# A change to a kernel

A Trainium2 kernel in Tile for eight cores. Each change is traced through the code before it is run; then its result is given, and at the end why.

## The reference

~~~python
import jax, jax.numpy as jnp
from jax import lax
import numpy as np
D_MODEL = 1024
BATCH = 1
SEQ = 512
DEPTH = 2
N_MIXERS = 2
RMS_EPS = 1e-6
GM_CHUNK = 128
GM_WIDTH = 2 * D_MODEL
GM_GROUPS = 8
GM_GROUP_DIM = GM_WIDTH // GM_GROUPS
RET_QK_DIM = 256
RET_HEADS = D_MODEL // RET_QK_DIM
RET_V_DIM = 2 * D_MODEL // RET_HEADS
RET_CHUNK = 128
ROPE_BASE = 10000.0
D_FF = 4 * D_MODEL
N_A = (DEPTH + 1) // 2
N_B = DEPTH // 2
kernel_name = "hybrid_gmlp_retention_trunk"
def rmsnorm(x, g):
    xf = x.astype(jnp.float32)
    y = xf * lax.rsqrt(jnp.mean(xf * xf, axis=-1, keepdims=True) + RMS_EPS)
    return (y * g.astype(jnp.float32)).astype(x.dtype)
def chunked_spatial_gating(xn, w_in, b_in, v_norm_g, w_s, b_s, w_out):
    B, S, _ = xn.shape
    nc = S // GM_CHUNK
    z = jax.nn.gelu(xn @ w_in + b_in)
    u, v = jnp.split(z, 2, axis=-1)
    v = rmsnorm(v, v_norm_g)
    v = v.reshape(B, nc, GM_CHUNK, GM_GROUPS, GM_GROUP_DIM)
    causal = jnp.tril(jnp.ones((GM_CHUNK, GM_CHUNK), dtype=bool))
    w = jnp.where(causal[None], w_s, 0.0)
    s = jnp.einsum('gts,bnsgc->bntgc', w, v) + b_s.T[:, :, None]
    s = s.reshape(B, S, GM_WIDTH)
    return (u * s) @ w_out
def rotary(t, cos, sin):
    t1, t2 = jnp.split(t, 2, axis=-1)
    return jnp.concatenate([t1 * cos - t2 * sin, t2 * cos + t1 * sin], axis=-1)
def retention(xn, w_in, head_norm_g, w_out):
    B, S, _ = xn.shape
    H, dk, dv, C = RET_HEADS, RET_QK_DIM, RET_V_DIM, RET_CHUNK
    nc = S // C
    f32 = jnp.float32
    proj = xn @ w_in
    q, k, v, g = jnp.split(proj, [H * dk, 2 * H * dk, 2 * H * dk + H * dv], axis=-1)
    q = q.reshape(B, S, H, dk).astype(f32)
    k = k.reshape(B, S, H, dk).astype(f32) * (dk ** -0.5)
    v = v.reshape(B, S, H, dv).astype(f32)
    pos = jnp.arange(S, dtype=f32)
    inv_freq = 1.0 / (ROPE_BASE ** jnp.linspace(0.0, 1.0, dk // 2, dtype=f32))
    ang = pos[:, None] * inv_freq[None, :]
    cos = jnp.cos(ang)[None, :, None, :]
    sin = jnp.sin(ang)[None, :, None, :]
    q = rotary(q, cos, sin)
    k = rotary(k, cos, sin)
    log_gamma = jnp.log(1.0 - 2.0 ** (-5.0 - jnp.arange(H, dtype=f32)))
    idx = jnp.arange(C, dtype=f32)
    diff = idx[:, None] - idx[None, :]
    inner_decay = jnp.where(diff >= 0, jnp.exp(log_gamma[:, None, None] * jnp.maximum(diff, 0.0)), 0.0)
    query_decay = jnp.exp(log_gamma[:, None] * (idx + 1.0))[None, :, :, None]
    key_decay = jnp.exp(log_gamma[:, None] * (C - 1.0 - idx))[None, :, :, None]
    chunk_decay = jnp.exp(log_gamma * C)[None, :, None, None]
    def to_chunks(t):
        return t.reshape(B, nc, C, H, t.shape[-1]).transpose(1, 0, 3, 2, 4)
    def step(state, qkv):
        qi, ki, vi = qkv
        scores = jnp.einsum('bhik,bhjk->bhij', qi, ki) * inner_decay
        o = jnp.einsum('bhij,bhjv->bhiv', scores, vi)
        o = o + jnp.einsum('bhik,bhkv->bhiv', qi * query_decay, state)
        state = state * chunk_decay + jnp.einsum('bhjk,bhjv->bhkv', ki * key_decay, vi)
        return state, o
    state0 = jnp.zeros((B, H, dk, dv), f32)
    _, o = lax.scan(step, state0, (to_chunks(q), to_chunks(k), to_chunks(v)))
    o = o.transpose(1, 0, 3, 2, 4).reshape(B, S, H, dv)
    o = rmsnorm(o, head_norm_g.reshape(H, dv)).reshape(B, S, H * dv)
    o = (o * jax.nn.silu(g.astype(f32))).astype(xn.dtype)
    return o @ w_out
def squared_relu_mlp(h, w1, w2):
    a = jax.nn.relu(h @ w1)
    return (a * a) @ w2
def setup_float32(seed: int = 0) -> dict:
    key = jax.random.key(0)
    ks = jax.random.split(key, 16)
    f32 = jnp.float32
    nrm = lambda k, shape, scale: jax.random.normal(k, shape, f32) * scale
    return {
        "x": nrm(ks[0], (BATCH, SEQ, D_MODEL), 1.0),
        "norm_mix_g": 1.0 + nrm(ks[1], (DEPTH, D_MODEL), 0.02),
        "norm_ffn_g": 1.0 + nrm(ks[2], (DEPTH, D_MODEL), 0.02),
        "a_w_in": nrm(ks[3], (N_A, D_MODEL, 2 * GM_WIDTH), D_MODEL ** -0.5),
        "a_b_in": nrm(ks[4], (N_A, 2 * GM_WIDTH), 0.02),
        "a_v_norm_g": 1.0 + nrm(ks[5], (N_A, GM_WIDTH), 0.02),
        "a_w_s": nrm(ks[6], (N_A, GM_GROUPS, GM_CHUNK, GM_CHUNK), GM_CHUNK ** -0.5),
        "a_b_s": 1.0 + nrm(ks[7], (N_A, GM_GROUPS, GM_CHUNK), 0.02),
        "a_w_out": nrm(ks[8], (N_A, GM_WIDTH, D_MODEL), GM_WIDTH ** -0.5),
        "b_w_in": nrm(ks[9], (N_B, D_MODEL, 2 * RET_HEADS * (RET_QK_DIM + RET_V_DIM)), D_MODEL ** -0.5),
        "b_head_norm_g": 1.0 + nrm(ks[10], (N_B, RET_HEADS * RET_V_DIM), 0.02),
        "b_w_out": nrm(ks[11], (N_B, RET_HEADS * RET_V_DIM, D_MODEL), (RET_HEADS * RET_V_DIM) ** -0.5),
        "mlp_w1": nrm(ks[12], (DEPTH, D_MODEL, D_FF), D_MODEL ** -0.5),
        "mlp_w2": nrm(ks[13], (DEPTH, D_FF, D_MODEL), D_FF ** -0.5),
        "final_norm_g": 1.0 + nrm(ks[14], (D_MODEL,), 0.02),
    }
def reference_float32(x, norm_mix_g, norm_ffn_g, a_w_in, a_b_in, a_v_norm_g, a_w_s, a_b_s, a_w_out,
              b_w_in, b_head_norm_g, b_w_out, mlp_w1, mlp_w2, final_norm_g):
    for i in range(DEPTH):
        h = rmsnorm(x, norm_mix_g[i])
        j = i // N_MIXERS
        if i % N_MIXERS == 0:
            h = chunked_spatial_gating(h, a_w_in[j], a_b_in[j], a_v_norm_g[j], a_w_s[j], a_b_s[j], a_w_out[j])
        else:
            h = retention(h, b_w_in[j], b_head_norm_g[j], b_w_out[j])
        x = x + h
        h = rmsnorm(x, norm_ffn_g[i])
        x = x + squared_relu_mlp(h, mlp_w1[i], mlp_w2[i])
    return rmsnorm(x, final_norm_g)
_drawn_inputs = setup_float32
def setup_float32(seed=0):
    import zlib
    import numpy as np
    out = dict(_drawn_inputs(seed))
    spreads = {}
    factors = {'a_b_in': 2.947,
     'a_v_norm_g': 16.573,
     'a_b_s': 18.127,
     'b_head_norm_g': 147.601,
     'final_norm_g': 23.462,
     'norm_ffn_g': 4.578}
    for name, (base, spread) in spreads.items():
        noise = np.random.default_rng([zlib.crc32(name.encode()), seed]).standard_normal(out[name].shape)
        drawn = base * np.exp(spread * noise) if base else spread * noise
        out[name] = __import__('jax').numpy.asarray(drawn.astype(out[name].dtype))
    for name, factor in factors.items():
        out[name] = (out[name] * factor).astype(out[name].dtype)
    return out
def setup_inputs():
    return {k: jnp.asarray(v).astype(jnp.bfloat16) for k, v in setup_float32(0).items()}
def reference(**inputs):
    out = reference_float32(**{k: v.astype(jnp.float32) for k, v in inputs.items()})
    return jax.tree.map(lambda v: v.astype(jnp.bfloat16), out)
~~~

## The kernel

This version passes the check below. Parts that the changes do not touch are left out, as marked.

~~~python
import numpy as np
import concourse.bass as bass
from concourse import mybir
from concourse import replica_groups as rg
G = [list(range(8))]
AF = mybir.ActivationFunctionType
ALU = mybir.AluOpType
AX = mybir.AxisListType
BF = mybir.dt.bfloat16
F32 = mybir.dt.float32
EPS = 1e-6
def input_shard_spec():
    c8 = ("core_a", "core_b", "hbm")
    return {
        "a_w_s": (None, c8, None, None),
        "a_b_s": (None, c8, None),
        "a_w_out": (None, c8, None),
        "b_w_out": (None, c8, None),
        "mlp_w1": (None, None, c8),
# ... lines 20 to 25 stand in the diff
    return np.asarray(a, np.float32).astype(ml_dtypes.bfloat16)
def _consts():
    f = np.float32
    inv = (1.0 / (f(10000.0) ** np.linspace(0.0, 1.0, 128, dtype=f))).astype(f)
    ang = np.arange(512, dtype=f)[:, None] * inv[None, :]
    cs = np.stack([np.cos(ang).T, np.sin(ang).T])
    lg = np.log(1.0 - 2.0 ** (-5.0 - np.arange(4, dtype=np.float64)))
    d = np.arange(512)[None, :] - np.arange(128)[:, None]
# ... lines 34 to 51 stand in the diff
    mm = nc.tensor.matmul
    V, S, P = nc.vector, nc.scalar, nc.gpsimd
    E = mybir.EngineType
    with tc.sbuf_pool(name="w", bufs=1) as wp, tc.sbuf_pool(name="act", bufs=1) as ap, \
            tc.sbuf_pool(name="rot", bufs=2) as rp, \
            tc.psum_pool(name="ps", bufs=6) as pp, tc.psum_pool(name="pss", bufs=2) as pq, \
            tc.manual_schedule(engines={E.PE, E.DVE, E.Activation, E.Pool, E.SP}):
        def ld(shape, src, name, dt=BF, eng=None, tag=None):
            t = wp.tile(shape, dt, name=name, tag=tag or name)
            (eng or nc.sync).dma_start(out=t[:], in_=src)
            return t
        def wld(src, name, tag=None):
            return ld([128, src.shape[0] // 128, src.shape[1]], src.rearrange("(k p) f -> p k f", p=128), name, tag=tag)
        x_d = ins["x"]
        aw = ins["a_w_in"][0]
        bw = ins["b_w_in"][0]
        xt = [None] * 4
        def ldx(c):
            xt[c] = ld([128, 1024], x_d[0, c * 128:(c + 1) * 128, :], f"xt{c}", tag=f"xt{c}")
# ... lines 71 to 79 stand in the diff
        mhalf = wp.tile([128, 4], F32, name="mhalf")
        V.memset(mhalf[:], -0.5)
        onesb = wp.tile([128, 128], BF, name="onesb")
        V.memset(onesb[:], 1.0)
        onesf = wp.tile([128, 128], F32, name="onesf")
        V.memset(onesf[:], 1.0)
        actw = wp.tile([128, 2], F32, name="actw")
        S.activation(actw[:], mhalf[:, 0:2], AF.Gelu_apprx_tanh)
        wv = wp.tile([128, 8, 256], BF, name="wv", tag="wv")
        for q in range(2):
            nc.sync.dma_start(out=wv[:, 4 * q:4 * q + 4, :], in_=aw[q * 512:(q + 1) * 512, bass.ds(pa + 2048, 256)].rearrange("(k p) f -> p k f", p=128))
        nc.sync.dma_start(out=grow[32:34, :], in_=ins["a_b_in"][0, bass.ds(pa, 256)].rearrange("(k p) -> k p", p=128))
        nc.sync.dma_start(out=grow[34:36, :], in_=ins["b_head_norm_g"][0].rearrange("(k p) -> k p", p=128))
        bvb = ld([128, 256], ins["a_b_in"][0, bass.ds(pa + 2048, 256)].partition_broadcast(128), "bvb")
        ldx(2)
        ldx(3)
        wu = wld(aw[:, bass.ds(pa, 256)], "wu", tag="wu")
        ws = ld([128, 128], ins["a_w_s"][0, 0], "ws")
        tri = ld([128, 128], tri_d[:, :], "tri")
        gvb = ld([128, 256], ins["a_v_norm_g"][0].partition_broadcast(128), "gvb")
        bs = ld([1, 128], ins["a_b_s"][0], "bs")
        xo = wp.tile([64, 1024], BF, name="xo")
        for h in range(2):
            nc.sync.dma_start(out=xo[h * 32:(h + 1) * 32, :], in_=x_d[0, bass.ds(ptk + h * 256, 32), :])
        pend = []
        def wpend(src, name, tag=None, parts=2):
            kn = src.shape[0] // 128
            t = wp.tile([128, kn, src.shape[1]], BF, name=name, tag=tag or name)
            r = src.rearrange("(k p) f -> p k f", p=128)
            st = kn // parts
            for q in range(parts):
# ... lines 111 to 113 left out
                pend.append(go)
            return t
        def load(n=1):
            for _ in range(n):
                if pend:
                    pend.pop(0)()
        wo = wld(ins["a_w_out"][0], "wo", tag="wo")
        w1, w2 = [None, None], [None, None]
        w1[0] = wpend(ins["mlp_w1"][0], "w1_0", parts=4)
        w2[0] = wpend(ins["mlp_w2"][0], "w2_0", parts=4)
        def mmps():
            return pp.tile([128, 512], F32, name="mmps")
        def smps():
            return pq.tile([128, 512], F32, name="smps")
        def bt(t):
            return t.unsqueeze(1).to_broadcast([128, 32, 8])
        def bb(t):
            return t.unsqueeze(2).to_broadcast([128, 32, 8])
        def two(t):
            return t.rearrange("p (b t) -> p b t", b=2)
        def buf_(shape, name, dt=BF):
            return ap.tile(shape, dt, name=name)
        gat = [[buf_([128, 256, 8], f"gat{i}{h}") for h in range(2)] for i in range(2)]
        gat.append(gat[0])
        rcv = [[buf_([128, 8, 256], f"rcv{i}{h}") for h in range(2)] for i in range(2)]
        rcv = rcv + rcv
        gvs = [buf_([128, 8, 2], f"gvs{h}", F32) for h in range(2)]
# ... lines 141 to 150 stand in the diff
                s = next(sems)
                inc = cc.remote_dma_broadcast_einops(dst, src, remote_sem=s, repeat="R p f -> S p R f")
                cc.wait_inc(s, inc, acquire=[dst])
            def alltoall(dst, src):
                s = next(sems)
                inc = cc.remote_dma_broadcast_einops(dst, src, remote_sem=s, rearrange="R p S f -> S p R f")
                cc.wait_inc(s, inc, acquire=[dst])
            def pairgather(dst, src):
                s = next(sems)
                for arm in tc.SwitchCoreId([E.Pool], n=128):
                    for x in range(2):
                        to = rg.get_cc_xor_peer_info(arm.logical, x)
                        cc.remote_dma(dst[:, arm.logical % 2, :, :], src, remote_sem=s, pid=to.peer_pid, routing_id=to.peer_routing_id, dma_engine_mask=to.peer_dma_mask)
                cc.wait_inc(s, 32, acquire=[dst])
            def gatherx(dst, x):
                allgather(dst[:].rearrange("p (r t) k -> p r (t k)", r=8), x[:].rearrange("p t k -> p (t k)"))
            for i in range(4):
# ... lines 168 to 174 stand in the diff
                    S.activation(junk[:], xt[c][:], AF.Square, accum_out=dst)
                else:
                    V.scalar_tensor_tensor(junk[:], xt[c][:], 1.0, xt[c][:], op0=ALU.mult, op1=ALU.mult, accum_out=dst)
            def rstat(ssq):
                rr = rp.tile([128, 2], F32, name="rr0")
                V.tensor_scalar(rr[:], ssq[:], 1.0 / 1024, EPS, op0=ALU.mult, op1=ALU.add)
                r0 = rp.tile([128, 2], F32, name="r0")
                P.tensor_tensor(r0[:], rr[:], mhalf[:, 0:2], op=ALU.pow)
                return r0
            def trans_mm(c):
                pt_ = pp.tile([128, 8, 128], BF, name="mmps")
                for k in range(8):
                    nc.tensor.transpose(pt_[:, k, :], xt[c][:, k * 128:(k + 1) * 128], eye[:])
                return pt_
            def trans_post(c, pt_, n):
                xT = xnT[c // 2][:, :, (c % 2) * 128:(c % 2) * 128 + 128]
                V.tensor_tensor(xT[:, 0:n, :], pt_[:, 0:n, :], gT[:, 0:n].unsqueeze(2).to_broadcast([128, n, 128]), op=ALU.mult)
                for k in range(n, 8):
                    S.activation(xT[:, k, :], pt_[:, k, :], AF.Copy, scale=gT[:, k:k + 1])
            def rowb(r0):
                dg = rp.tile([128, 2, 128], BF, name="dgo")
                for c in range(2):
# ... lines 197 to 203 stand in the diff
                psv = mmps()
                for c in range(2):
                    o = psv[:, c * 256:(c + 1) * 256]
                    for k in range(8):
                        mm(o, xnT[h][:, k, c * 128:(c + 1) * 128], wv[:, k, :], start=k == 0, stop=k == 7)
                return psv
            def V_pre(psv, r0):
                pre = rp.tile([128, 2, 256], F32, name="pre", tag="ropec")
                for c in range(2):
                    V.scalar_tensor_tensor(pre[:, c, :], psv[:, c * 256:(c + 1) * 256], r0[:, c:c + 1], bvb[:], op0=ALU.mult, op1=ALU.add)
                return pre
            def V_post(h, pre, dve):
                vs = rp.tile([128, 2, 256], BF, name="vs")
                vss = rp.tile([128, 2], F32, name="vss")
                junk = rp.tile([128, 1024], BF, name="junk")
                S.activation(vs[:], pre[:], AF.Gelu_apprx_tanh)
                S.activation(junk[:, :256], vs[:, 0, :], AF.Square, accum_out=vss[:, 0:1])
                if dve:
                    V.scalar_tensor_tensor(junk[:, 256:512], vs[:, 1, :], 1.0, vs[:, 1, :], op0=ALU.mult, op1=ALU.mult, accum_out=vss[:, 1:2])
                else:
                    S.activation(junk[:, 256:512], vs[:, 1, :], AF.Square, accum_out=vss[:, 1:2])
                allgather(gvs[h][:], vss[:])
                return vs
            def V_gain(vs):
                vgt = rp.tile([128, 2, 256], BF, name="vgt")
                V.tensor_tensor(vgt[:], vs[:], gvb[:].unsqueeze(1).to_broadcast([128, 2, 256]), op=ALU.mult)
                return vgt
            def U_mm(h, cb, hook=None):
                psu = mmps()
                for k in range(8):
                    if k == 4 and hook:
                        hook()
                    mm(psu[:, 0:256], wu[:, k, cb * 128:(cb + 1) * 128], xnT[h][:, k, :], start=k == 0, stop=k == 7)
                return psu
            def U_post(ut, psu, cb, rb):
                pre = rp.tile([128, 256], F32, name="upre")
                V.tensor_tensor(pre[:], psu[:, 0:256], rb[:], op=ALU.mult)
                S.activation(ut[:, cb, :], pre[:], AF.Gelu_apprx_tanh, bias=gT[:, 32 + cb:33 + cb])
# ... lines 242 to 244 left out
            def out_mm(w, kn, y, hooks={}):
                ps = [None] * 4
                PS[0] = ps
                ks = [[0, 1], [2, 3]] if kn == 4 else [[0, 1]]
                for pi, kk in enumerate(ks):
                    for q in range(4):
                        if pi == 0:
                            ps[q] = mmps()
                        for b in range(2):
                            d = 2 * q + b
                            for k in kk:
                                mm(ps[q][:, b * 256:(b + 1) * 256], w[:, k, d * 128:(d + 1) * 128], y[:, k, :], start=k == 0 and b == 0, stop=k == kn - 1, skip_group_check=True)
                        if (pi, q) in hooks:
                            hooks[(pi, q)]()
                return ps
            def out_post(h, ps, i, engs="AAVA"):
                src = rp.tile([128, 256, 8], BF, name="src", tag="src")
                for q in range(4):
                    dst, p_ = src[:, :, 2 * q:2 * q + 2].rearrange("p t b -> p b t"), two(ps[q][:])
                    if i == 2:
                        dst = src[:].rearrange("p (s k t) l -> p k s (t l)", s=8, k=8)[:, 2 * q:2 * q + 2]
                        p_ = ps[q][:].rearrange("p (b s t) -> p b s t", b=2, s=8)
                    if engs[q] == "A":
                        S.activation(dst, p_, AF.Copy)
                    elif engs[q] == "V":
                        V.tensor_copy(dst, p_)
                    else:
                        S.activation(dst[:, 0, :], ps[q][:, 0:256], AF.Copy)
                        V.tensor_copy(dst[:, 1, :], ps[q][:, 256:512])
                alltoall(rcv[i][h][:], src[:].rearrange("p (s t) k -> p s (t k)", s=8))
            def sum8(i, h, on_pe):
                r = rcv[i][h]
                if on_pe:
                    pz = smps()
# ... lines 279 to 281 left out
                a = rp.tile([128, 4, 256], BF, name="sa")
# ... lines 283 to 288 left out
            def sq_of(x):
                sq = rp.tile([128, 32, 8], BF, name="sq")
                S.activation(sq[:], x[:], AF.Square)
                return sq
            def rinv2(sq):
                pz = smps()
                for k in range(8):
                    mm(pz[:, 0:32], onesb[:], sq[:, :, k], start=k == 0, stop=k == 7)
                a = rp.tile([128, 32], F32, name="ra")
                V.tensor_scalar(a[:], pz[:, 0:32], 1.0 / 1024, EPS, op0=ALU.mult, op1=ALU.add)
                b = rp.tile([128, 32], F32, name="rb")
                V.reciprocal(b[:], a[:])
                return b
            def rinv_a(sq):
                pz = smps()
# ... lines 304 to 312 left out
            def rinv_b(dg):
                pr = smps()
                mm(pr[:, 0:32], onesf[0:32, :], dg[:], start=True, stop=True)
                return pr[:, 0:32]
            xown = [ap.tile([128, 32, 8], F32, name=f"xown{h}") for h in range(2)]
            def own():
                po = pp.tile([128, 8, 64], BF, name="mmps")
                for k in range(8):
                    nc.tensor.transpose(po[:, k, :], xo[:, k * 128:(k + 1) * 128], eye[0:64, 0:64])
# ... lines 322 to 324 left out
            def prep_ws():
                pw = pp.tile([128, 128], BF, name="mmps")
                nc.tensor.transpose(pw[:], ws[:], eye[:])
                V.tensor_tensor(wT[:], pw[:], tri[:], op=ALU.mult)
            def RV_a(h):
                t1 = rp.tile([128, 2], F32, name="t1")
                V.tensor_reduce(t1[:], gvs[h][:].rearrange("p r c -> p c r"), axis=AX.X, op=ALU.add)
                t2 = rp.tile([128, 2], F32, name="t2")
                V.tensor_scalar(t2[:], t1[:], 1.0 / 2048, EPS, op0=ALU.mult, op1=ALU.add)
# ... lines 334 to 336 left out
            def RV_b(rv):
                wts = rp.tile([128, 2, 128], BF, name="wts")
                for c in range(2):
                    V.tensor_scalar(wts[:, c, :], wT[:], rv[:, c:c + 1], None, op0=ALU.mult)
                return wts
            def SP_mm(wts, vgt):
                pss = mmps()
                mm(pss[:], onesb[0:1, :], bs[:].unsqueeze(1).to_broadcast([1, 4, 128]), start=True, stop=False, skip_group_check=True)
                for cb in range(2):
                    for c in range(2):
                        o = pss[:, cb * 256 + c * 128: cb * 256 + (c + 1) * 128]
                        mm(o, vgt[:, c, cb * 128:(cb + 1) * 128], wts[:, c, :], start=False, stop=True, skip_group_check=True)
                return pss
            def SP_post(pss, ut):
                y = rp.tile([128, 2, 256], BF, name="y")
                V.tensor_tensor(y[:], two(pss[:]), ut[:], op=ALU.mult)
                return y
            def send_g(h, x, g0, gi):
                xg = rp.tile([128, 32, 8], BF, name="xg")
                V.tensor_tensor(xg[:], x[:], bt(gT[:, g0:g0 + 8]), op=ALU.mult)
                gatherx(gat[gi][h], xg)
            def res0(i, h, x, name, on_pe):
                z = sum8(i, h, on_pe)
                t = ap.tile([128, 32, 8], F32, name=f"{name}{h}")
                V.tensor_tensor(t[:], z, x[:], op=ALU.add)
                return t
            def mlp_res(i, h, x, rr, on_pe=False):
                z = sum8(i, h, on_pe)
                t0 = rp.tile([128, 32, 8], F32, name="t0")
                V.tensor_tensor(t0[:], z, bb(rr[:]), op=ALU.mult)
                t = ap.tile([128, 32, 8], F32, name=f"xr{i}{h}")
                V.tensor_tensor(t[:], t0[:], x[:], op=ALU.add)
                return t
            def MI(h, l, gi, hooks={}, keep=0):
                h2 = rp.tile([128, 4, 256], BF, name="h2")
                for f in range(4):
                    psh = mmps()
                    if f == 0:
                        for _ in range(keep):
                            mm(psh[:], warm[:, 0:128], warm[:], start=True, stop=True)
                    for k in range(8):
                        mm(psh[:, 0:256], w1[l][:, k, f * 128:(f + 1) * 128], gat[gi][h][:, :, k], start=k == 0, stop=k == 7)
                    hr = rp.tile([128, 256], F32, name="hr")
                    S.activation(hr[:], psh[:, 0:256], AF.Relu)
                    V.tensor_tensor(h2[:, f, :], hr[:], hr[:], op=ALU.mult)
                    if f in hooks:
# ... lines 383 to 389 stand in the diff
                x2[h] = mlp_res(1, h, x1[h], r2[h], on_pe)
                send_g(h, x2[h], 8, 1)
                sqs[h] = sq_of(x2[h])
            def ret_rows(h, dg):
                pr = rinv_b(dg)
                rs = rp.tile([128, 32], F32, name="rs")
                V.tensor_copy(rs[:], pr)
                allgather(grb[h][:], rs[:])
            def ret_tabs(h):
                rb = grb[h][:].rearrange("p r t -> p (r t)")
                c_ = rp.tile([128, 2, 256], F32, name="csr")
                V.tensor_tensor(c_[:], cs[:, :, h * 256:(h + 1) * 256], rb.unsqueeze(1).to_broadcast([128, 2, 256]), op=ALU.mult)
                csr[h] = c_
            def ret_cols(h):
                rb = grb[h][:].rearrange("p r t -> p (r t)")
                pz = smps()
                for c in range(2):
                    mm(pz[:, c:c + 1], rb[0:1, c * 128:(c + 1) * 128], onesf[0:1, 0:1], start=True, stop=True)
                t = rp.tile([128, 2], F32, name="rcl")
                S.activation(t[:], pz[:, 0:2], AF.Copy)
                return t
            def projT(h, w, hook=None):
                gt = gat[1][h]
                ps = mmps()
                for b in range(2):
                    for k in range(8):
                        mm(ps[:, b * 256:(b + 1) * 256], w[:, k, b * 128:(b + 1) * 128], gt[:, :, k], start=k == 0, stop=k == 7)
                    if b == 0 and hook:
                        hook()
                return ps
            def rope_a(h, ps):
                m1 = rp.tile([128, 2, 256], F32, name="ropec")
                m2 = rp.tile([128, 2, 256], F32, name="ropes")
                cT = csr[h][:, 0, :].unsqueeze(1).to_broadcast([128, 2, 256])
                sT = csr[h][:, 1, :].unsqueeze(1).to_broadcast([128, 2, 256])
                V.tensor_tensor(m1[:], two(ps[:]), cT, op=ALU.mult)
                V.tensor_tensor(m2[:], two(ps[:]), sT, op=ALU.mult)
                return m1, m2
            def rope_b(h, m):
# ... lines 429 to 431 left out
                V.tensor_tensor(r[:, 1, :], m1[:, 1, :], m2[:, 0, :], op=ALU.add)
                pairgather(qk[h][:], r[:])
            def rope(h, ps):
                rope_b(h, rope_a(h, ps))
            def EV_mm(h, hook=None):
                gt = gat[1][h]
                psv = mmps()
                for c in range(2):
                    for k in range(8):
                        mm(psv[:, c * 256:(c + 1) * 256], gt[:, c * 128:(c + 1) * 128, k], wbv[:, k, :], start=k == 0, stop=k == 7)
# ... lines 442 to 445 left out
                for c in range(2):
                    S.activation(v_[:, c, :], psv[:, c * 256:(c + 1) * 256], AF.Copy, scale=rc[:, c:c + 1])
# ... lines 448 to 450 left out
            def EG_scale(h, psg):
                rb = grb[h][:].rearrange("p r t -> p (r t)")
                g_ = rp.tile([128, 2, 256], F32, name="gsc", tag="ropes")
                V.tensor_tensor(g_[:], two(psg[:]), rb.unsqueeze(1).to_broadcast([128, 2, 256]), op=ALU.mult)
                return g_
            def EG_silu(h, g_):
                s_ = rp.tile([128, 2, 256], BF, name="sg")
                S.activation(s_[:], g_[:], AF.Silu)
                sg[h] = s_
            def SC(h):
                sTs = []
                for jb in range(2 * h + 2):
# ... lines 463 to 465 left out
                    ps = mmps()
                    for kb in range(2):
                        mm(ps[:, :n], qk[jb // 2][:, 1, kb, (jb % 2) * 128:(jb % 2) * 128 + 128], qk[h][:, 0, kb, i0:256], start=kb == 0, stop=kb == 1)
                    st = rp.tile([128, 256], BF, name=f"st{jb}")
                    V.tensor_tensor(st[:, :n], ps[:, :n], dec[:, dd:dd + n], op=ALU.mult)
                    sTs.append((st, i0, n))
                return sTs
            def O_mm(h, sTs):
                po_ = mmps()
                for db in range(2):
                    for jb, (st, i0, n) in enumerate(sTs):
                        mm(po_[:, db * 256 + i0: db * 256 + 256], vr[jb // 2][:, jb % 2, db * 128:(db + 1) * 128], st[:, :n], start=jb == 0, stop=jb == 2 * h + 1)
                osq = rp.tile([128, 2, 256], BF, name="osq")
                S.activation(osq[:], two(po_[:]), AF.Square)
                return po_, osq
            def O_y(h, po_):
                y = rp.tile([128, 2, 256], BF, name="y")
                for db in range(2):
                    V.scalar_tensor_tensor(y[:, db, :], po_[:, db * 256:(db + 1) * 256], gT[:, 34 + db:35 + db], sg[h][:, db, :], op0=ALU.mult, op1=ALU.mult)
                return y
            def O_ss(h, osq):
                pz = smps()
                for db in range(2):
                    mm(pz[:, 0:256], onesb[:], osq[:, db, :], start=db == 0, stop=db == 1)
                oss = rp.tile([128, 8, 32], F32, name="oss")
                S.activation(oss[:], pz[:, 0:256].rearrange("p (s t) -> p s t", s=8), AF.Copy)
                alltoall(gro[h][:], oss[:])
            def RO_a(h):
                pz = smps()
                for q in range(8):
                    mm(pz[0:32, q // 2:q // 2 + 1], gro[h][0:1, q, :], onesf[0:1, 0:1], start=q % 2 == 0, stop=q % 2 == 1)
                a = rp.tile([32, 4], F32, name="m2")
                V.tensor_scalar(a[:], pz[0:32, 0:4], 1.0 / 512, EPS, op0=ALU.mult, op1=ALU.add)
# ... lines 499 to 501 left out
                V.tensor_tensor(dg[:], eye[0:32, 0:32].unsqueeze(1).to_broadcast([32, 4, 32]), b[:].unsqueeze(2).to_broadcast([32, 4, 32]), op=ALU.mult)
                return dg
            def RO_b(dg):
                pr = smps()
                mm(pr[:, 0:128], onesf[0:32, :], dg[:].rearrange("p d t -> p (d t)"), start=True, stop=True)
                rob = rp.tile([128, 4, 32], BF, name="robh")
                S.activation(rob[:], pr[:, 0:128].rearrange("p (d t) -> p d t", d=4), AF.Copy)
                return rob
            def ro_scale(h, rob):
                sc = rp.tile([128, 2, 4, 8, 32], BF, name="sc", tag="src")
                r = rcv[2][h][:].rearrange("p (d w) (k t) -> p w d k t", w=2, k=8)
                for w in range(2):
                    V.tensor_tensor(sc[:, w], r[:, w], rob[:].unsqueeze(2).to_broadcast([128, 4, 8, 32]), op=ALU.mult)
                return sc
            def res3_mm(sc, pz, qs):
                for q in qs:
                    mm(pz[:, 0:256], eye[:], sc[:, q // 4, q % 4].rearrange("p k t -> p (k t)"), start=q == 0, stop=q == 7)
# ... lines 519 to 527 stand in the diff
                rob = rp.tile([128, 256], F32, name="rob")
                S.activation(rob[:], pr[:, 0:256], AF.Copy)
                return rob
            sq_a = rp.tile([128, 2], F32, name="ssq0")
            sq_b = rp.tile([128, 2], F32, name="ssq0")
            ssq0(0, True, sq_a[:, 0:1])
            ssq0(1, True, sq_a[:, 1:2])
            pt0 = trans_mm(0)
            gvecs(0, 16)
            trans_post(0, pt0, 5)
            pt1 = trans_mm(1)
            trans_post(1, pt1, 8)
            r_a = rstat(sq_a)
            pv0 = V_mm(0)
            dg_a = rowb(r_a)
            ssq0(2, True, sq_b[:, 0:1])
            pre0 = V_pre(pv0, r_a)
            vs0 = V_post(0, pre0, False)
# ... lines 546 to 552 stand in the diff
            ssq0(3, True, sq_b[:, 1:2])
            u0 = newut()
            pu00 = U_mm(0, 0)
            U_post(u0, pu00, 0, rb_a)
            pu01 = U_mm(0, 1)
            vg0 = V_gain(vs0)
            r_b = rstat(sq_b)
            rv0 = RV_a(0)
# ... lines 561 to 594 left out
            S.activation(actw[:], mhalf[:, 0:2], AF.Silu)
            hd = nc.sync.snap((pid // 2) * 256 + (pid % 2) * 1024)
            wqk = wpend(bw[:, bass.ds(hd, 256)], "wqk", tag="wv")
            wbv = wpend(bw[:, bass.ds(pa + 2048, 256)], "wbv")
            wbg = wpend(bw[:, bass.ds(pa + 4096, 256)], "wbg")
            sq = {}
            def m0a():
                r2[0] = rinv2(sq10)
            def m0b():
                x1[1] = res0(0, 1, xown[1], "x1", False)
                send_g(1, x1[1], 16, 0)
                sq[1] = sq_of(x1[1])
                load(2)
            h20 = MI(0, 0, 0, hooks={0: m0a, 2: m0b})
            cs = ld([128, 2, 512], cs_d[:, :, :].rearrange("a p t -> p a t"), "cs")
            dec = ld([128, 512], dec_d[bass.ds(pid, 1), :, :].rearrange("o p n -> p (o n)"), "dec")
            def m0c():
                r2[1] = rinv2(sq[1])
            po = out_mm(w2[0], 4, h20)
            out_post(0, po, 1)
            load(2)
            h21 = MI(1, 0, 0, hooks={0: m0c, 3: lambda: x2sum(0, True)})
            load(4)
            def m1a():
                sq["d"] = rinv_a(sqs[0])
            def m1b():
                ret_rows(0, sq["d"])
            po = out_mm(w2[0], 4, h21, hooks={(0, 3): m1a, (1, 2): m1b})
            out_post(1, po, 1)
            load(8)
            wbo = wpend(ins["b_w_out"][0], "wbo", tag="wo")
            w1[1] = wpend(ins["mlp_w1"][1], "w1_1", parts=4)
            w2[1] = wpend(ins["mlp_w2"][1], "w2_1", parts=4)
# ... lines 628 to 658 left out
            EG_post(1, psg1)
            pz3 = smps()
            res3_mm(sc0, pz3, range(4))
            oo1, osq1 = O_mm(1, sT1)
            res3_mm(sc0, pz3, range(4, 8))
            res3(0, pz3)
            yy1 = O_y(1, oo1)
            O_ss(1, osq1)
# ... lines 667 to 673 stand in the diff
                m2a()
                m2b()
            def m2c():
                st["sc"] = ro_scale(1, RO_b(st["ro"]))
            def m2d():
                pz = smps()
# ... lines 680 to 793 stand in the diff
~~~

## The check

Each version is built for the chip and then run in the instruction-level simulator with its race detector on. The run must end, and the outputs must be finite and agree with the reference within bounds. A version can fail by a data race, a semaphore race, a deadlock, NaN or inf, wrong values, a read of memory that it has not written, or a refusal by the build. The simulator fills memory that was never written with NaN and refuses most reads of bytes that still belong to an earlier tile. Tile gives a tile its slot at its first write; tiles of one tag take their slots in the order in which the code first writes them, while other ready work may be reordered; a deadlock over slots is found when the kernel is built. The race detector takes semaphore waits and drains, with what follows from them, as order. Queue order serves between TensorE's matmuls and transposes, except in the row-tile case below; on another engine it does not order a compute instruction's write after an earlier compute instruction's read, whatever the distance. It also counts as data races, when nothing orders them, two engines on one PSUM bank and 32-partition quadrant, reads included; two matmuls from different row tiles of one tiling mode into one bank and quadrant; and two Pool instructions in which different Q7 cores both read or both write the same 16 partitions, the cores being counted from each operand's start partition. A wait on an engine's compute instruction covers its earlier compute instructions. Most reads of SBUF or PSUM bytes last written under another tensor's name are refused, padding included.

## Change 1, to the kernel above

~~~diff
--- before.py
+++ after.py
@@ -20,6 +20,7 @@
         "mlp_w2": (None, c8, None),
         "a_v_norm_g": (None, c8),
         "b_head_norm_g": (None, c8),
+        "final_norm_g": (c8,),
     }
 def _bf(a):
     import ml_dtypes
@@ -34,18 +35,15 @@
     dec = np.stack([np.where(d >= 0, np.exp(l * np.maximum(d, 0)), 0.0) / 16.0 for l in lg])
     dec8 = np.repeat(dec, 2, axis=0)
     tri = (np.arange(128)[None, :] >= np.arange(128)[:, None])
-    p = np.arange(128)
-    gm = ((p[None, :, None] // 16 == np.arange(8)[:, None, None]) & (p[None, :, None] % 16 == np.arange(16)[None, None, :])).astype(np.float32)
-    return _bf(cs), _bf(dec8), _bf(np.eye(128)), _bf(tri), gm
+    return _bf(cs), _bf(dec8), _bf(np.eye(128)), _bf(tri)
 def kernel(tc, ins, outs):
     nc = tc.nc
     out = outs[0]
-    cs_n, dec_n, eye_n, tri_n, gm_n = _consts()
+    cs_n, dec_n, eye_n, tri_n = _consts()
     cs_d = nc.inline_tensor(cs_n, "c_rope")
     dec_d = nc.inline_tensor(dec_n, "c_decay")
     eye_d = nc.inline_tensor(eye_n, "c_eye")
     tri_d = nc.inline_tensor(tri_n, "c_tri")
-    gm_d = nc.inline_tensor(gm_n, "c_gm")
     pid = nc.sync.partition_id()
     pa = pid * 256
     ptk = pid * 32
@@ -71,9 +69,8 @@
         ldx(0)
         ldx(1)
         eye = ld([128, 128], eye_d[:, :], "eye", eng=nc.scalar)
-        grow = wp.tile([44, 128], BF, name="grow")
+        grow = wp.tile([36, 128], BF, name="grow")
         nc.scalar.dma_start(out=grow[0:16, :], in_=ins["norm_mix_g"].rearrange("l (k p) -> (l k) p", p=128))
-        nc.scalar.dma_start(out=grow[36:44, :], in_=ins["final_norm_g"].rearrange("(k p) -> k p", p=128))
         nc.scalar.dma_start(out=grow[16:32, :], in_=ins["norm_ffn_g"].rearrange("l (k p) -> (l k) p", p=128))
         warm = wp.tile([128, 512], BF, name="warm")
         V.memset(warm[:], 1.0)
@@ -141,10 +138,11 @@
         gro = [buf_([128, 8, 32], f"gro{h}", F32) for h in range(2)]
         grb = [buf_([128, 8, 32], f"grb{h}", F32) for h in range(2)]
         qk = [buf_([128, 2, 2, 256], f"qk{h}") for h in range(2)]
-        gfs = [buf_([128, 8, 1], f"gfs{i}", F32) for i in range(4)]
+        gr3 = [buf_([128, 8, 32], f"gr3{h}", F32) for h in range(2)]
+        gx3 = [buf_([128, 8, 32], f"gx3{h}") for h in range(2)]
         rcf = [[rcv[1][h][:].rearrange("p s f -> p (s f)")[:, i * 1024:(i + 1) * 1024].rearrange("p (s f) -> p s f", s=8) for i in range(2)] for h in range(2)]
-        gfn = [[gat[1][h][:].rearrange("p t k -> p (t k)")[:, i * 1024:(i + 1) * 1024] for i in range(2)] for h in range(2)]
-        shared = [t[:] for l in (*gat[:2], *rcv[:2], gvs, gro, gfs, grb, qk) for t in l]
+        gfn = [[gat[1 - h][i][:].rearrange("p t k -> p (t k)")[:, 0:1040].rearrange("p (r f) -> p r f", r=8) for i in range(2)] for h in range(2)]
+        shared = [t[:] for l in (*gat[:2], *rcv[:2], gvs, gro, gr3, gx3, grb, qk) for t in l]
         with tc.collective(replica_groups=G, shared_outs=shared, sems=32) as cc:
             sems = iter(cc.sems)
             def allgather(dst, src):
@@ -168,7 +166,7 @@
                 wps = mmps()
                 mm(wps[:], warm[:, 0:128], warm[:], start=True, stop=True)
             xnT = [ap.tile([128, 8, 256], BF, name=f"xnT{h}", tag=f"xnT{h}") for h in range(2)]
-            gT = wp.tile([128, 44], F32, name="gT")
+            gT = wp.tile([128, 36], F32, name="gT")
             def ssq0(c, on_act, dst):
                 junk = rp.tile([128, 1024], BF, name="junk")
                 if on_act:
@@ -197,7 +195,7 @@
                     V.tensor_scalar(dg[:, c, :], eye[:], r0[:, c:c + 1], None, op0=ALU.mult)
                 return dg
             def gvecs(lo, hi):
-                pg = pq.tile([128, 44], BF, name="smps")
+                pg = pq.tile([128, 36], BF, name="smps")
                 nc.tensor.transpose(pg[:, 0:hi - lo], grow[lo:hi, :], eye[lo:hi, lo:hi])
                 V.tensor_copy(gT[:, lo:hi], pg[:, 0:hi - lo])
             def V_mm(h):
@@ -383,7 +381,7 @@
                         hooks[f]()
                 return h2
             x1, r2, x2 = [None] * 2, [None] * 2, [None] * 2
-            x3, r3 = [None] * 2, [None] * 2
+            r3 = [None] * 2
             csr, sqs = [None] * 2, [None] * 2
             vr, sg = [None] * 2, [None] * 2
             def x2sum(h, on_pe):
@@ -519,9 +517,21 @@
             def res3(h, pz):
                 t = ap.tile([128, 32, 8], F32, name=f"x3{h}")
                 V.tensor_tensor(t[:], pz[:, 0:256].rearrange("p (k t) -> p t k", k=8), x2[h][:], op=ALU.add)
-                x3[h] = t
                 send_g(h, t, 24, 2)
                 sq["3", h] = sq_of(t)
+                xa = rp.tile([128, 8, 32], BF, name="xa3")
+                V.tensor_copy(xa[:], t[:].rearrange("p t k -> p k t"))
+                alltoall(gx3[h][:], xa[:])
+            def r3_send(h):
+                allgather(gr3[h][:], rinv2(sq["3", h])[:])
+            def r3_cols(h):
+                rb = gr3[h][:].rearrange("p r t -> p (r t)")
+                pz = smps()
+                for c in range(2):
+                    mm(pz[:, c:c + 1], rb[0:1, c * 128:(c + 1) * 128], onesf[0:1, 0:1], start=True, stop=True)
+                t = rp.tile([128, 2], F32, name="r3c")
+                S.activation(t[:], pz[:, 0:2], AF.Copy)
+                r3[h] = t
             def ROB(dg):
                 pr = smps()
                 mm(pr[:, 0:256], onesb[:], dg[:].rearrange("p c t -> p (c t)"), start=True, stop=True)
@@ -546,7 +556,7 @@
             load(4)
             pt2 = trans_mm(2)
             pt3 = trans_mm(3)
-            gvecs(0, 44)
+            gvecs(0, 36)
             trans_post(2, pt2, 8)
             trans_post(3, pt3, 8)
             rb_a = ROB(dg_a)
@@ -667,7 +677,7 @@
             po1 = out_mm(wbo, 2, yy1)
             out_post(1, po1, 2, engs="AAAA")
             def m2a():
-                r3[0] = rinv2(sq["3", 0])
+                r3_send(0)
             def m2b():
                 st["ro"] = RO_a(1)
             def m2ab():
@@ -680,114 +690,76 @@
                 res3_mm(st["sc"], pz, range(8))
                 res3(1, pz)
             h20 = MI(0, 1, 2, hooks={0: m2ab, 2: m2c})
-            gm = ld([128, 16], gm_d[bass.ds(pid, 1), :, :].rearrange("o p n -> p (o n)"), "gm", dt=F32)
-            fin = [dict(), dict()]
+            gfb = ld([128, 128], ins["final_norm_g"][:].partition_broadcast(128), "gfb")
+            fin = {}
             def f_mm(w, h2, i, hooks={}):
-                y = h2[:].rearrange("p k (s t) -> p k s t", s=8)[:, :, :, 16 * i:16 * i + 16]
-                n = 4 if i == 0 else 2
-                ps = [mmps() for _ in range(8 // n)]
-                order = [(d, k) for k in range(4) for d in range(8)] if i == 0 else [(d, k) for d in range(8) for k in range(4)]
-                for j, (d, k) in enumerate(order):
-                    mm(ps[d // n][:, (d % n) * 128:(d % n) * 128 + 128], w[:, k, d * 128:(d + 1) * 128], y[:, k], start=k == 0 and (d % n == 0 or i == 1), stop=k == 3, skip_group_check=True)
+                n = 512 if i == 0 else 256
+                nb = 1024 // n
+                ps = [mmps() for _ in range(nb)]
+                order = [(b, k) for k in range(4) for b in range(nb)] if i == 0 else [(b, k) for b in range(nb) for k in range(4)]
+                for j, (b, k) in enumerate(order):
+                    mm(ps[b][:, 0:n], h2[:, k, i * 128:(i + 1) * 128], w[:, k, b * n:(b + 1) * n], start=k == 0, stop=k == 3)
                     if j in hooks:
                         hooks[j]()
                 return ps
             def f_send(h, i, ps):
-                src = rp.tile([128, 128, 8], BF, name="srcf", tag="sa")
-                n = 8 // len(ps)
+                src = rp.tile([128, 1024], BF, name="srcf", tag="sa")
+                n = 1024 // len(ps)
                 for q, p_ in enumerate(ps):
-                    dst = src[:, :, n * q:n * q + n].rearrange("p t b -> p b t")
-                    p_ = p_[:, 0:n * 128].rearrange("p (b t) -> p b t", b=n)
                     if q % 2 == 1:
-                        S.activation(dst, p_, AF.Copy)
+                        S.activation(src[:, q * n:(q + 1) * n], p_[:, 0:n], AF.Copy, scale=r3[h][:, i:i + 1])
                     else:
-                        V.tensor_copy(dst, p_)
-                alltoall(rcf[h][i], src[:].rearrange("p (s t) k -> p s (t k)", s=8))
+                        V.tensor_scalar(src[:, q * n:(q + 1) * n], p_[:, 0:n], r3[h][:, i:i + 1], None, op0=ALU.mult)
+                alltoall(rcf[h][i], src[:].rearrange("p (s f) -> p s f", s=8))
             def f_sum(h, i):
                 pz = mmps()
+                mm(pz[:, 0:128], gx3[h][:, 4 * i:4 * i + 4, :].rearrange("p r t -> p (r t)"), eye[:], start=True, stop=False)
                 for q in range(8):
-                    mm(pz[:, 0:128], eye[:], rcf[h][i][:, q, :], start=q == 0, stop=q == 7)
-                z = pz[:, 0:128].rearrange("p (t k) -> p t k", k=8)
-                ts = slice(16 * i, 16 * i + 16)
-                t0 = rp.tile([128, 16, 8], F32, name="ft0")
-                V.tensor_tensor(t0[:], z, r3[h][:, ts].unsqueeze(2).to_broadcast([128, 16, 8]), op=ALU.mult)
-                x4 = rp.tile([128, 16, 8], F32, name="fx4")
-                V.tensor_tensor(x4[:], t0[:], x3[h][:, ts, :], op=ALU.add)
-                xg = rp.tile([128, 16, 8], BF, name="fxg")
-                V.tensor_tensor(xg[:], x4[:], gT[:, 36:44].unsqueeze(1).to_broadcast([128, 16, 8]), op=ALU.mult)
-                s_ = rp.tile([128, 16, 8], BF, name="fsq")
-                S.activation(s_[:], x4[:], AF.Square)
-                fin[h, i] = dict(sq=s_)
-                allgather(gfn[h][i].rearrange("p (r f) -> p r f", r=8), xg[:].rearrange("p t k -> p (t k)"))
-            def f_ssq(h, i):
-                pz = smps()
-                mm(pz[:, 0:128], onesb[:], fin[h, i]["sq"][:].rearrange("p t k -> p (t k)"), start=True, stop=True)
-                oss = rp.tile([128, 1], F32, name="fss")
-                junk = rp.tile([128, 16, 8], BF, name="fjk")
-                V.scalar_tensor_tensor(junk[:], pz[:, 0:128].rearrange("p (t k) -> p t k", k=8), 1.0, gm[:].unsqueeze(2).to_broadcast([128, 16, 8]), op0=ALU.mult, op1=ALU.mult, accum_out=oss[:])
-                allgather(gfs[2 * h + i][:], oss[:])
-            def f_out_mm(h, i):
-                g = gfn[h][i].rearrange("p (t k) -> p t k", k=8)
-                pts = []
-                for b in range(2):
-                    pt_ = pp.tile([128, 4, 128], BF, name="mmps")
-                    for k in range(4):
-                        nc.tensor.transpose(pt_[:, k, :], g[:, :, 4 * b + k], eye[:])
-                    pts.append(pt_)
-                fin[h, i]["pt"] = pts
+                    mm(pz[:, 0:128], eye[:], rcf[h][i][:, q, :], start=False, stop=q == 7)
+                xg = rp.tile([128, 130], BF, name="fxg")
+                junk = rp.tile([128, 128], BF, name="fjk")
+                V.tensor_tensor(xg[:, 0:128], pz[:, 0:128], gfb[:], op=ALU.mult)
+                S.activation(junk[:], pz[:, 0:128], AF.Square, accum_out=xg[:, 128:130].bitcast(F32))
+                allgather(gfn[h][i], xg[:])
             def f_rows(h, i):
                 t1 = rp.tile([128, 1], F32, name="ft1")
-                V.tensor_reduce(t1[:], gfs[2 * h + i][:].rearrange("p r o -> p o r"), axis=AX.X, op=ALU.add)
+                V.tensor_reduce(t1[:], gfn[h][i][:, :, 128:130].bitcast(F32).rearrange("p r o -> p o r"), axis=AX.X, op=ALU.add)
                 t2 = rp.tile([128, 1], F32, name="ft2")
                 V.tensor_scalar(t2[:], t1[:], 1.0 / 1024, EPS, op0=ALU.mult, op1=ALU.add)
                 rf = rp.tile([128, 1], F32, name="rf")
                 P.tensor_tensor(rf[:], t2[:], mhalf[:, 0:1], op=ALU.pow)
-                fin[h, i]["r"] = rf
+                fin[h, i] = rf
             def f_out(h, i):
-                rf = fin[h, i]["r"]
-                fo = rp.tile([128, 1024], BF, name="fo", tag="junk")
-                o = out[0, h * 256:(h + 1) * 256, :].rearrange("(r j) c -> r j c", r=8)
-                for b in range(2):
-                    sl = slice(b * 512, (b + 1) * 512)
-                    p_ = fin[h, i]["pt"][b][:].rearrange("p k d -> p (k d)")
-                    if b == 1:
-                        S.activation(fo[:, sl], p_, AF.Copy, scale=rf[:, 0:1])
-                    else:
-                        V.tensor_scalar(fo[:, sl], p_, rf[:, 0:1], None, op0=ALU.mult)
-                    nc.sync.dma_start(out=o[:, 16 * i:16 * i + 16, sl], in_=fo[:, sl])
-            fin = {}
-            pa0 = f_mm(w2[1], h20, 0, hooks={15: m2d})
+                rf = fin[h, i]
+                fo = rp.tile([128, 8, 128], BF, name="fo", tag="junk")
+                g = gfn[h][i]
+                V.tensor_scalar(fo[:, 0:4, :], g[:, 0:4, 0:128], rf[:, 0:1], None, op0=ALU.mult)
+                S.activation(fo[:, 4:8, :], g[:, 4:8, 0:128], AF.Copy, scale=rf[:, 0:1])
+                for b, eng in ((0, nc.sync), (1, nc.scalar if h == 1 else nc.sync)):
+                    eng.dma_start(out=out[0, h * 256 + i * 128: h * 256 + (i + 1) * 128, b * 512:(b + 1) * 512], in_=fo[:, 4 * b:4 * b + 4, :].rearrange("p r f -> p (r f)"))
+            r3_cols(0)
+            pa0 = f_mm(w2[1], h20, 0, hooks={3: m2d})
             f_send(0, 0, pa0)
             pb0 = f_mm(w2[1], h20, 1)
             f_send(0, 1, pb0)
-            sq31 = sq["3", 1]
             def fa0():
-                r3[1] = rinv2(sq31)
+                r3_send(1)
                 f_sum(0, 0)
-            def fa2():
-                f_ssq(0, 0)
-                f_sum(0, 1)
-            h21 = MI(1, 1, 2, hooks={1: fa0, 3: fa2})
+            h21 = MI(1, 1, 2, hooks={1: fa0, 3: lambda: f_sum(0, 1)})
             def fb0():
-                f_ssq(0, 1)
-                f_out_mm(0, 0)
+                r3_cols(1)
                 f_rows(0, 0)
                 f_out(0, 0)
             def fb1():
-                f_out_mm(0, 1)
                 f_rows(0, 1)
                 f_out(0, 1)
-            pa1 = f_mm(w2[1], h21, 0, hooks={19: fb0})
+            pa1 = f_mm(w2[1], h21, 0, hooks={3: fb0})
             f_send(1, 0, pa1)
-            pb1 = f_mm(w2[1], h21, 1, hooks={15: fb1})
+            pb1 = f_mm(w2[1], h21, 1, hooks={7: fb1})
             f_send(1, 1, pb1)
             f_sum(1, 0)
-            f_ssq(1, 0)
             f_sum(1, 1)
-            f_ssq(1, 1)
-            f_out_mm(1, 0)
             f_rows(1, 0)
             f_out(1, 0)
-            f_out_mm(1, 1)
             f_rows(1, 1)
             f_out(1, 1)
~~~

### Trace

1. The hunks in order.
- Shard spec: `final_norm_g` becomes 128 values per core.
- `_consts`: the `gm` table and its inline tensor go.
- `grow` shrinks from 44 to 36 rows, and its `final_norm_g` load goes.
- Shared buffers: `gfs` goes; `gr3` [128,8,32] F32 and `gx3` [128,8,32] BF come. `gfn[h][i]` becomes the first 1040 elements of `gat[1 - h][i]`, viewed [128,8,130].
- `gT`, `pg` and `gvecs(0, 36)` go to 36 columns.
- `res3` adds `xa3` and an alltoall into `gx3`; `r3_send` and `r3_cols` are new.
- The tail: `f_mm` is now token-major, `f_send` scales by `r3`, `f_sum` adds x3 on PE and packs a sum of squares into columns 128:130 of `fxg`, `f_ssq` and `f_out_mm` go, and `f_out` writes whole rows.

2. Does `gT` still cover its readers? The rows of `grow` are 0:16, 16:32, 32:34 and 34:36, and each has a DMA. The highest reads are `gT[:, 32 + cb:33 + cb]`, up to 33, `gT[:, 34 + db:35 + db]`, up to 35, and `send_g(h, t, 24, 2)`, 24..31. The reader of 36:44 was the old `f_sum`, which is gone. The transpose takes [36,128] with `eye[0:36,0:36]`. Closed.

3. `gfb` loads `ins["final_norm_g"][:].partition_broadcast(128)`. The local vector has 1024/8 = 128 values, so [128,128] matches. It holds features pid*128.., given the same `c8` order that the other sharded inputs use. Its first reader is `f_sum`, after the load.

4. Semaphores: `sems=32`, one `next(sems)` per collective. In pairs: gvs, rcv0, gat0, rcv1, gat1, grb, qk, gro, rcv2 and gat2 give 20. Old tail: rcf 4, gfn 4, gfs 4, so 32. New tail: gr3 2, gx3 2, rcf 4, gfn 4, again 32. Each has its own semaphore, so no wait can be met by another transfer, and the iterator does not run dry.

5. Is `gx3` indexed correctly? `t` is [p, t, k] with feature k*128+p for the 32 own tokens. `xa` is [p, k, t], and block k goes to core k. Core k gets `gx3[p, r, t]`, the value for feature k*128+p and token r*32+t. `f_sum` uses `gx3[h][:, 4 * i:4 * i + 4, :]` as a [128,128] stationary with `eye` moving. The Trainium skill (TensorE) gives lhsT.T @ rhs, so the output is [token, feature] for tokens i*128..i*128+127. Rounding x3 to bf16 costs about 2^-9 relative, comparable with the output's own rounding.

6. `f_mm`, i=0: n=512, nb=2, eight matmuls, two banks, b inner. First trip (b0,k0) start; fourth pair (b1,k3) stop. Each bank has one group. i=1: n=256, nb=4, sixteen matmuls, four banks of the six. Hooks at 3 and 7 lie inside 8 and 16, so `m2d`, `fb0` and `fb1` are all called. The stationary is `h2[:, k, i*128:(i+1)*128]`, the moving operand w2 columns, width at most 512. The result is [token, feature], contraction over the core's 512 hidden units. Correct.

7. `r3`: `r3_send` gathers `rinv2` [128,32], equal on all partitions because `onesb` sums them, into `gr3[p, r, t]`. `r3_cols` multiplies `rb[0:1, c*128:(c+1)*128]` by one, giving a token column. Two `start=True` matmuls share one bank, the second clearing the first's bits; neither accumulates further, so data stay. `rinv2` is the squared reciprocal norm, which squared ReLU needs. `sq["3", 0]` is set by `res3(0, pz3)` before `m2ab`; `sq["3", 1]` by `m2d` inside `pa0`, before `fa0`. `r3[1]` is set in `fb0`, before `f_send(1, 0, pa1)`. Order holds.

8. `f_send`: `src` splits into 8 blocks of 128 features, block s to core s, which owns those features. For n=512, q0 goes to VectorE and q1 to ScalarE; they are different PSUM tiles. `rcf[h][i]` is half of `rcv[1][h]`, 1024 elements, unchanged.

9. Could a peer overwrite `gat` while it is still read? `gfn[0][i]` lies in `gat[1][i]`, last read by the layer-1 projections. A peer writes it after `f_sum(0, i)`, which needs `rcf[0][i]` from every core; each core sends that only after PE has finished matmuls behind those projections. `gfn[1][0]` is `gat[0][0]`, read by `MI(0, 1, 2)`; `gfn[1][1]` is `gat[0][1]`, read by `MI(1, 1, 2)`. Their writes follow `rcf[1][i]` from every core, which needs all of `h21`. The Trainium skill states that MATMULs complete in program order, so the waits cover the reads. `gfn[0]` and the `MI(1)` input `gat[0][1]` are distinct tiles.

10. `f_sum` lets VectorE and ScalarE both read `pz`, one bank. That would be a collision if unordered. Tile serializes same-bank accesses of two engines within a tensor, and both are reads of the one tile `pz`. Closed by that tracking; `manual_schedule` fixes order, not the dependences. The accumulating chain starts once (`start=True` on gx3) and stops at q=7.

11. Packed sum: `xg[:, 128:130].bitcast(F32)` starts at byte 256, one fp32. In `gfn` the row is 260 bytes, a multiple of 4, and offset 256 is aligned for every r. The tile is fully written (0:128 by VectorE, 128:130 by ScalarE) before the gather. All 1040 elements are written under the name `gat`. `f_rows` reduces eight fp32 values at stride 65, then adds EPS after 1/1024. The squares use ungained `pz`, as the reference needs.

12. A suspicion on the packing: the DMA carries fp32 as two bf16. A low half with all exponent bits set looks like NaN or inf in bf16. With 128 tokens, 8 cores and 4 gathers, about 16 of 4096 such halves would match. A same-dtype copy keeps bits, and the compute reader sees only F32. `f_out` reads only `0:128`. Trouble arises only if the finite check inspects DMA payloads by dtype; nothing printed says so. This stays a residual risk.

13. `f_out`: `fo[:, r, f]` is feature r*128+f for token p. Columns b*512 match `fo[:, 4*b:4*b+4]`, rows h*256+i*128. The tag "junk" has the same 2048 bytes. ScalarE may issue DMAs, as `eye` does. The Pool `pow` on [128,1] has the form of `rstat`.

14. Slots: `r3_cols` and `m2d` each take `smps` and free it by their own copy; `f_mm` tiles are drained by `f_send` before the next `f_mm`, and the hooks inside `f_mm` take no `mmps`. `MI` with `f_sum` holds few of six. SBUF growth is about 2 KiB: gr3 2048, gx3 1024 and xa3 1024 bytes added, against ft0 and fx4, 2048 bytes removed, with small rest; the total cannot be formed from the printed lines.

15. Weighing: layout, semaphores, cross-core reuse and slots close. The riskiest new access is the remote write into `gat[1 - h][i]`, closed by `f_sum` needing `rcf` from all cores. The fp32 packing in a bf16 gather is the main doubt, then the build's acceptance of `bitcast`. The forecast is a pass.

Verdict before the run: it passes the check (chance of passing: 77 in 100).

### Result

The version produced NaN or inf.

~~~text
concourse.bass_interp.WorkerFailure: Worker process crashed during simulation: 1 (exit code 1), 2 (exit code 1), 3 (exit code 1), 4 (exit code 1)
Worker 1 raised bass_rust.NonfiniteError: fxg_1901 has 1 nan elements, 0.006009615384615385%
(The other workers' errors are in this exception's `raised`, and on stderr.)
~~~

## Trying a fix

Step 12 found it as a residual risk. The message's 0.006009615384615385% is one element in 128 × 130, the whole bf16 tile `fxg`, so one half of an fp32 sum bitcast into columns 128:130 reads as NaN. Those two columns must hold ordinary finite bf16 numbers.

~~~diff
--- before.py
+++ after.py
@@ -720,9 +720,14 @@
                 junk = rp.tile([128, 128], BF, name="fjk")
                 V.tensor_tensor(xg[:, 0:128], pz[:, 0:128], gfb[:], op=ALU.mult)
-                S.activation(junk[:], pz[:, 0:128], AF.Square, accum_out=xg[:, 128:130].bitcast(F32))
+                ss = rp.tile([128, 1], F32, name="fss")
+                S.activation(junk[:], pz[:, 0:128], AF.Square, accum_out=ss[:])
+                V.tensor_copy(xg[:, 128:129], ss[:])
+                V.scalar_tensor_tensor(xg[:, 129:130], xg[:, 128:129], -1.0, ss[:], op0=ALU.mult, op1=ALU.add)
                 allgather(gfn[h][i], xg[:])
             def f_rows(h, i):
+                t0 = rp.tile([128, 2], F32, name="ft0")
+                V.tensor_reduce(t0[:], gfn[h][i][:, :, 128:130].rearrange("p r o -> p o r"), axis=AX.X, op=ALU.add)
                 t1 = rp.tile([128, 1], F32, name="ft1")
-                V.tensor_reduce(t1[:], gfn[h][i][:, :, 128:130].bitcast(F32).rearrange("p r o -> p o r"), axis=AX.X, op=ALU.add)
+                V.tensor_tensor(t1[:], t0[:, 0:1], t0[:, 1:2], op=ALU.add)
                 t2 = rp.tile([128, 1], F32, name="ft2")
                 V.tensor_scalar(t2[:], t1[:], 1.0 / 1024, EPS, op0=ALU.mult, op1=ALU.add)
~~~

Column 128 carries the rounded sum and column 129 its rounding residue, both finite bf16 values; adding all 16 received values restores the sum to roughly 16 bits. The gather keeps its shape, its count and its 1040 elements. Two tiny tiles are added per slot. VectorE now waits for the ScalarE square, which waits for no later VectorE work, so no cycle arises. A hidden race or value fault in the untested tail is the remaining risk. Chance of passing: 84 in 100.

The patched version passed the check.

The run confirms that the check passes once columns 128 and 129 hold finite bf16 numbers; it does not measure the sum's precision, and the patched version was not run on a chip. The patch removes the non-finite bf16 elements that the check refused, a fault of the check alone and not of the values that `f_rows` read, and it keeps the packed gather of 130 columns. It gives up the exact fp32 sum for a rounded value and its rounded residue, and adds two VectorE instructions to `f_sum` and one to `f_rows`. The printed lines show no other bitcast to mend.

## Why change 1 failed

The deciding rule comes from the message: its share is counted over the tile's bf16 elements, so finiteness is judged in that dtype, whatever the bits stand for. The access that raised it is likely the read by `allgather(gfn[h][i], xg[:])`, which the message does not name.

Before the change each sum travelled alone: `oss`, an F32 tile, was gathered into the F32 buffer `gfs`, and `fxg` held only bf16 products.

On a chip only the checker objects: the gather is a bf16-to-bf16 copy, `f_rows` reads the pair as F32, and `f_out` reads only `0:128`.

The trace in hindsight. Step 12 described the mechanism, with the right count ("about 16 of 4096"), and then left it as a residual risk with "nothing printed says so". The check lists NaN or inf as a failure, and `fxg` is declared `BF`. Together these made a dtype-wise finiteness check the natural reading, and about 16 expected hits made a failure nearly certain if that check exists.

Step 11 checked alignment, stride 65 and full writing of the packed columns, but not what the low half looks like in the tile's own dtype. Step 15 ranked the remote write into `gat[1 - h][i]` as the riskiest new access, called the packing the main doubt, and still forecast a pass. The semaphore count of 32 and the feature layout stand: the patched version keeps both and passes, and no second fault showed.

To carry over. When a change packs fp32 bits into a bf16 tile through `bitcast` and sends the tile as bf16, count how often a half would decode as NaN or inf, since this simulator can judge such a payload's finiteness as bf16.
